# A change to a kernel

A Trainium2 kernel in Tile. Each change is traced through the code before it is run; then its result is given, and at the end why.

## The inputs

From the reference program:

~~~python
D_MODEL = 1024
BATCH = 1
SEQ = 1024
DEPTH = 1
SSD_EXPAND = 2
SSD_D_INNER = SSD_EXPAND * D_MODEL
SSD_HEAD_DIM = 64
SSD_N_HEADS = SSD_D_INNER // SSD_HEAD_DIM
SSD_N_GROUPS = 4
SSD_HEADS_PER_GROUP = SSD_N_HEADS // SSD_N_GROUPS
SSD_D_STATE = 128
SSD_CONV_WIDTH = 4
SSD_CHUNK = 128
SSD_CONV_DIM = SSD_D_INNER + 2 * SSD_N_GROUPS * SSD_D_STATE
DT_MIN = 1e-3
DT_MAX = 1e-1
SC_WIDTH = D_MODEL
SC_CONV_WIDTH = 3
N_BRANCHES = 2
D_FF = 2816
FFN_CONV_WIDTH = 3
EPS = 1e-6
IN_SPLIT_SIZES = (SSD_D_INNER, SSD_CONV_DIM, SSD_N_HEADS,
                  SC_WIDTH, SC_WIDTH, SC_WIDTH, N_BRANCHES * D_MODEL)
D_IN_PROJ = sum(IN_SPLIT_SIZES)
kernel_name = "hybrid_ssd_shortconv_adaln_block"
_drawn_inputs = setup_inputs
def setup_inputs(seed: int = 0) -> dict:
    key = jax.random.key(seed)
    ks = jax.random.split(key, 32)
    f32 = jnp.float32
    def dense(k, fan_in, fan_out, scale=1.0):
        return jax.random.normal(k, (DEPTH, fan_in, fan_out), f32) * (scale * fan_in ** -0.5)
    def gain(k, n):
        return 1.0 + 0.05 * jax.random.normal(k, (DEPTH, n), f32)
    def small(k, shape, s=0.02):
        return s * jax.random.normal(k, shape, f32)
    u = jax.random.uniform(ks[8], (DEPTH, SSD_N_HEADS), f32)
    dt0 = jnp.exp(u * (np.log(DT_MAX) - np.log(DT_MIN)) + np.log(DT_MIN))
    dt_bias = dt0 + jnp.log(-jnp.expm1(-dt0))
    a_log = jnp.log(jax.random.uniform(ks[9], (DEPTH, SSD_N_HEADS), f32, 1.0, 16.0))
    return {
        "x": jax.random.normal(ks[0], (BATCH, SEQ, D_MODEL), f32),
        "c": jax.random.normal(ks[1], (BATCH, D_MODEL), f32),
        "ada_w": dense(ks[2], D_MODEL, 6 * D_MODEL, 0.5),
        "ada_b": small(ks[3], (DEPTH, 6 * D_MODEL)),
        "mix_pre_g": gain(ks[4], D_MODEL),
        "mix_post_g": gain(ks[5], D_MODEL),
        "w_in": dense(ks[6], D_MODEL, D_IN_PROJ),
        "ssd_conv_w": jax.random.normal(ks[7], (DEPTH, SSD_CONV_WIDTH, SSD_CONV_DIM), f32) * SSD_CONV_WIDTH ** -0.5,
        "ssd_conv_b": small(ks[10], (DEPTH, SSD_CONV_DIM)),
        "ssd_dt_bias": dt_bias,
        "ssd_a_log": a_log,
        "ssd_d": 1.0 + 0.1 * jax.random.normal(ks[11], (DEPTH, SSD_N_HEADS), f32),
        "ssd_norm_g": gain(ks[12], SSD_D_INNER),
        "w_ssd_out": dense(ks[13], SSD_D_INNER, D_MODEL),
        "sc_conv_w": jax.random.normal(ks[14], (DEPTH, SC_CONV_WIDTH, SC_WIDTH), f32) * SC_CONV_WIDTH ** -0.5,
        "w_sc_out": dense(ks[15], SC_WIDTH, D_MODEL),
        "w_o": dense(ks[16], D_MODEL, D_MODEL),
        "ffn_pre_g": gain(ks[17], D_MODEL),
        "ffn_post_g": gain(ks[18], D_MODEL),
        "w_up": dense(ks[19], D_MODEL, 2 * D_FF),
        "ffn_conv_w": jax.random.normal(ks[20], (DEPTH, FFN_CONV_WIDTH, 2 * D_FF), f32) * FFN_CONV_WIDTH ** -0.5,
        "ffn_conv_b": small(ks[21], (DEPTH, 2 * D_FF)),
        "w_down": dense(ks[22], D_FF, D_MODEL),
    }
def setup_inputs(seed=0):
    import zlib
    import numpy as np
    out = dict(_drawn_inputs(seed))
    spreads = {}
    factors = {'mix_post_g': 3.4,
     'ssd_conv_b': 8.0,
     'ssd_d': 4.643,
     'ssd_norm_g': 6.223,
     'ffn_pre_g': 2.99,
     'ffn_post_g': 3.975,
     'ffn_conv_b': 7.261}
    for name, (base, spread) in spreads.items():
        noise = np.random.default_rng([zlib.crc32(name.encode()), seed]).standard_normal(out[name].shape)
        drawn = base * np.exp(spread * noise) if base else spread * noise
        out[name] = __import__('jax').numpy.asarray(drawn.astype(out[name].dtype))
    for name, factor in factors.items():
        out[name] = (out[name] * factor).astype(out[name].dtype)
    return out
~~~

## The kernel

This version passes the check below. Parts that the changes do not touch are left out, as marked.

~~~python
from contextlib import ExitStack
import concourse.bass as bass
import concourse.tile as tile
from concourse import mybir
from concourse.masks import make_identity
from concourse._compat import with_exitstack
F32 = mybir.dt.float32
F32R = mybir.dt.float32r
BF16 = mybir.dt.bfloat16
AF = mybir.ActivationFunctionType
ALU = mybir.AluOpType
P = 128
T = 1024
D = 1024
KT = D // P
NG = 4
NCH = 8
DFF = 2816
KF = DFF // P
EPS = 1e-6
# ... lines 21 to 27 left out
def hybrid_kernel(ctx: ExitStack, tc: tile.TileContext, x, pack, ada_w, w_in,
                  w_ssd, w_sc, w_o, w_up, w_down, out):
    nc = tc.nc
    V, S, G, PE, SY = nc.vector, nc.scalar, nc.gpsimd, nc.tensor, nc.sync
    const = ctx.enter_context(tc.tile_pool(name="const", bufs=1))
    rawp = ctx.enter_context(tc.tile_pool(name="rawp", bufs=4))
# ... lines 34 to 36 left out
    small = ctx.enter_context(tc.tile_pool(name="small", bufs=4))
    dram = ctx.enter_context(tc.tile_pool(name="dram", bufs=1, space=bass.MemoryType.DRAM))
    class Scope:
        def __init__(self):
            self.es = ExitStack()
        def pool(self, name, bufs, **kw):
            return self.es.enter_context(tc.tile_pool(name=name, bufs=bufs, **kw))
        def psum(self, name, bufs):
            return self.pool(name, bufs, space=bass.MemoryType.PSUM)
        def close(self):
            self.es.close()
    cur = {}
    def evt(name):
        return ev.tile([P, T], F32, tag="ev", name=name)
    def qt(name):
        return qp.tile([P, 512], F32, tag="q", name=name)
    def bank(name):
        return cur["sp"].tile([P, 512], F32, tag="sp", name=name)
    def double(name):
        return cur["pm"].tile([P, 2, 512], F32, tag="mm", name=name)
    def kept(ins):
        return tc.keep_in_program_order(ins)
    npack = sum(n for _, n in PACK)
    pk = const.tile([P, npack], F32, name="pk")
# ... lines 61 to 63 left out
    for nm, n in PACK:
        cv[nm] = pk[:, off:off + n]
        off += n
    ident = const.tile([P, P], F32, name="ident")
    make_identity(nc, ident)
    ones = const.tile([P, P], F32, name="ones")
# ... lines 70 to 75 stand in the diff
    ysc_d = [dram.tile([P, T], F32, name=f"ysc_d{i}") for i in range(KT)]
    gate_d = [dram.tile([P, T], F32, name=f"gate_d{i}") for i in range(16)]
    f_d = [dram.tile([P, T], F32, name=f"f_d{i}") for i in range(KF)]
    x1_d = [dram.tile([P, D], F32, name=f"x1_d{i}") for i in range(NCH)]
    g_d = dram.tile([P, D], F32, name="g_d")
# ... lines 81 to 91 stand in the diff
        SY.dma_start(raw, src)
        return raw
    def split(src, hi, lo):
        S.copy(hi, src)
        V.tensor_sub(lo, src, hi.bitcast(F32))
    def load_split(src, name):
        raw = load_raw(src, name)
        hi = cur["wp"].tile([P, T], F32R, tag="hi", name=name + "_hi")
        lo = cur["wp"].tile([P, T], F32R, tag="lo", name=name + "_lo")
        split(raw, hi, lo)
        return [(hi[:, k * P:(k + 1) * P], lo[:, k * P:(k + 1) * P]) for k in range(8)]
    def small_split(src, name):
        hi = cur["ws"].tile([P, 512], F32R, tag="whi", name=name + "_hi")
        lo = cur["ws"].tile([P, 512], F32R, tag="wlo", name=name + "_lo")
        split(src, hi, lo)
        return [(hi[:, k * P:(k + 1) * P], lo[:, k * P:(k + 1) * P]) for k in range(4)]
    def gemm_into(ps, A, W):
        n = len(A)
        for k in range(n):
            wh, wl = W[k]
            for th in range(2):
                ah, al = A[k][th]
                PE.matmul(ps[th], wh, ah, start=(k == 0), stop=False)
                PE.matmul(ps[th], wh, al, start=False, stop=False)
            for th in range(2):
                PE.matmul(ps[th], wl, A[k][th][0], start=False, stop=(k == n - 1))
    def gemm(A, W, name):
        ps = cur["pm"].tile([P, 2, 512], F32, tag="mm", name=name)
        gemm_into([ps[:, 0, :], ps[:, 1, :]], A, W)
        return ps.rearrange("p a b -> p (a b)")
    def product(ps, A, W, first):
        for k in range(4):
            wh, wl = W[k]
            ah, al = A[k]
            skip = not first
            PE.matmul(ps, wh, ah, start=(first and k == 0), stop=False, skip_group_check=skip)
# ... lines 128 to 200 stand in the diff
        return pool.tile([P, 512], F32R, tag="sx", name=name)
    def split_act(src, name, pool=None):
        d = (new_act(name + "h", pool), new_act(name + "l", pool))
        split(src, *d)
        return d
# ... lines 206 to 211 stand in the diff
                pc = load_raw(ada_w[k * P:(k + 1) * P, i * D:(i + 1) * D], f"{name}_p{k}")
            for h in range(2):
                if early:
                    src = cur["ws"].tile([P, 512], F32, tag="whi", name=f"{name}_p{k}_{h}")
                    SY.dma_start(src, ada_w[k * P:(k + 1) * P, i * D + h * 512:i * D + h * 512 + 512])
                else:
                    src = pc[:, h * 512:h * 512 + 512]
                if k == 0:
# ... lines 220 to 234 stand in the diff
            r = v
        return r
    def plus_one(r, g):
# ... lines 238 to 247 stand in the diff
            d = qt(f"{name}_d{hf}")
            for j in range(4):
                V.tensor_scalar(d[:, j * P:(j + 1) * P], ident, r[:, hf * 4 + j:hf * 4 + j + 1], None, op0=ALU.mult)
            ds.append(d)
        yield
        ps = double(f"{name}_bc")
        for hf in range(2):
            PE.matmul(ps[:, hf, :], ones, ds[hf], start=True, stop=True)
            sl = slice(hf * 512, hf * 512 + 512)
            if dst is not None:
                S.copy(dst[:, sl], ps[:, hf, :])
            else:
                e = qt(f"{name}_e{hf}")
                S.copy(e, ps[:, hf, :])
# ... lines 262 to 282 stand in the diff
            if engines[k % len(engines)] == "A":
                S.activation(t, ps, AF.Identity, scale=s[:, k:k + 1], bias=b[:, k:k + 1])
            else:
                V.tensor_scalar(t, ps, s[:, k:k + 1], b[:, k:k + 1], op0=ALU.mult, op1=ALU.add)
            yield t
    def build_lower(ts, A, name, alloc, plain=None):
        keep = {"21": [], "s1": []}
        for k, t in enumerate(ts):
            if k < 4:
                keep["21"].append(t)
                if plain is not None:
                    SY.dma_start(a21_d[k], t)
                    plain.append(split_act(t, f"{name}21_{k}", cur["sx"]))
            else:
                A["22"].append(split_act(t, f"{name}22_{k}"))
                u = alloc(f"{name}_ks1_{k}")
                G.tensor_tensor(u, t, keep["21"][k - 4], op=ALU.add)
                keep["s1"].append(u)
        return keep
    def split_s1(A, keep, name):
        A["s1"] = [split_act(t, f"{name}s1_{k}") for k, t in enumerate(keep["s1"])]
    def build_upper(ts, A, keep, name):
        s2, s3, s4 = [], [], []
        for k, t in enumerate(ts):
            if k < 4:
                A["11"].append(split_act(t, f"{name}11_{k}"))
                s2.append(cur["sx"].tile([P, 512], F32, tag="sx", name=f"{name}_s2_{k}"))
                G.tensor_tensor(s2[k], keep["s1"][k], t, op=ALU.subtract)
                s3.append(qt(f"{name}_s3_{k}"))
                V.tensor_sub(s3[k], t, keep["21"][k])
            else:
                A["12"].append(split_act(t, f"{name}12_{k}"))
                V.tensor_sub(t, t, s2[k - 4])
                s4.append(t)
        return s2, s3, s4
    def finish_upper(A, sums, name):
        s2, s3, s4 = sums
        A["s2"] = [split_act(t, f"{name}s2_{k}", None if k < 2 else cur["sx"]) for k, t in enumerate(s2)]
        A["s4"] = [split_act(t, f"{name}s4_{k}", cur["sx"]) for k, t in enumerate(s4)]
        A["s3"] = [split_act(t, f"{name}s3_{k}", cur["sx"]) for k, t in enumerate(s3)]
    def operands():
        return {n: [] for n in ("11", "12", "22", "s1", "s2", "s3", "s4")}
    def pair_scope():
# ... lines 326 to 334 stand in the diff
        xs = []
        for j in range(4):
            i = th * 4 + j
            src = x[i * P:(i + 1) * P, :]
            if th:
                xt = evt(f"x{i}")
# ... lines 341 to 347 stand in the diff
    xs1 = load_x(1)
    s1 = plus_one(ada_chan(1, "sc1", True), "mix_pre_g")
    xs0 = load_x(0)
    sh1 = ada_chan(0, "sh1", True)
    def sxt(name):
        return cur["sx"].tile([P, 512], F32, tag="sx", name=name)
    A1 = operands()
    a21 = []
    keep = build_lower(channels(xs1, 1, s1, sh1, "h", lambda k, n: sxt(n) if k < 4 else qt(n)), A1, "h", sxt, a21)
    split_s1(A1, keep, "h")
    sums = build_upper(channels(xs0, 0, s1, sh1, "h"), A1, keep, "h")
    finish_upper(A1, sums, "h")
# ... lines 360 to 366 stand in the diff
            S.activation(dtv[:, th * 512:th * 512 + 512], pss[th], AF.Identity, bias=cv["dt_bias"])
    def dt_phase():
        nega = const.tile([P, 1], F32, name="nega")
        S.activation(nega, cv["a_log"], AF.Exp)
        V.tensor_scalar(nega, nega, -1.0, None, op0=ALU.mult)
        for th in range(2):
            v = dtv[:, th * 512:th * 512 + 512]
            e = qt(f"dt_e{th}")
            V.scalar_tensor_tensor(e, v, -1.0, v, op0=ALU.mult, op1=ALU.min)
            S.activation(e, e, AF.Exp)
            u = qt(f"dt_u{th}")
            V.tensor_scalar(u, e, 1.0, None, op0=ALU.add)
            l = qt(f"dt_l{th}")
            S.activation(l, u, AF.Ln)
            V.tensor_scalar(v, v, 0.0, None, op0=ALU.max)
            V.tensor_add(v, v, l)
            V.scalar_tensor_tensor(e, u, -1.0, e, op0=ALU.add, op1=ALU.subtract)
# ... lines 384 to 386 left out
            a = qt(f"dt_a{th}")
            V.tensor_scalar(a, v, nega, None, op0=ALU.mult)
            cs = qt(f"dt_cs{th}")
            for c in range(4):
                sl = slice(c * P, (c + 1) * P)
                V.tensor_tensor_scan(cs[:, sl], ones, a[:, sl], 0.0, op0=ALU.mult, op1=ALU.add)
            SY.dma_start(acs_d[th * 4:th * 4 + 4].rearrange("c h l -> h c l"),
                         cs[0:32, :].rearrange("h (c l) -> h c l", c=4))
            st = qt(f"dt_st{th}")
            V.tensor_copy(st[0:32, :], cs[0:32, :])
            V.tensor_copy(st[32:64, :], v[32:64, :])
            S.copy(st[64:96, :], cs[64:96, :])
            for c in range(4):
                sl = slice(c * P, (c + 1) * P)
                S.activation(st[96:128, sl], cs[96:128, sl], AF.Exp, scale=-1.0,
                             bias=cs[96:128, c * P + P - 1:c * P + P])
# ... lines 403 to 416 stand in the diff
            w = cv["ssd_w"][:, t * 4:t * 4 + 4]
            v = evt(f"xv{t}")
            S.activation(v, u, AF.Identity, scale=w[:, 3:4], bias=cv["ssd_b"][:, t:t + 1])
            for k in (2, 1, 0):
                s = 3 - k
                V.scalar_tensor_tensor(v[:, s:], u[:, :T - s], w[:, k:k + 1], v[:, s:], op0=ALU.mult, op1=ALU.add)
# ... lines 423 to 429 stand in the diff
    for g in range(NG):
        for j in range(0, 6, 2):
            xbc_pair(g, j)
        if g == 0:
            sts = list(dt_phase())
        for j in range(0, 4, 2):
            z_pair(g, j)
        if g == 1:
# ... lines 438 to 443 stand in the diff
    cur["pm"] = pss.psum("pm", 2)
    cur["sp"] = pss.psum("sp", 4)
    for k in range(4):
        t = qt(f"a21r{k}")
        SY.dma_start(t, a21_d[k])
        a21[k] = split_act(t, f"a21b_{k}")
    A1p = [(A1["11"][k], a21[k]) for k in range(4)] + [(A1["12"][k], A1["22"][k]) for k in range(4)]
    ph = Scope()
    ld = ph.pool("ld", 2)
    sw = ph.pool("sw", 1)
    mask = sw.tile([P, P], F32, name="mask")
    G.memset(mask, 1.0)
    G.affine_select(out=mask, in_=mask, pattern=[[1, P]], base=0, channel_multiplier=-1,
                    compare_op=ALU.is_ge, fill=0.0)
    def bc(ap, n):
        return ap.unsqueeze(2).to_broadcast([P, ap.shape[1], n])
    pend = []
    late = []
    def ssd_norm():
# ... lines 463 to 469 stand in the diff
    def ssd_late():
        rs, pn, y2, yo, g, c = late.pop(0)
        kept(PE.matmul(pn[:, 0:P], ones, rs, start=True, stop=True))
        V.tensor_tensor(y2, y2, pn[:, 0:P].unsqueeze(1).to_broadcast([P, 4, P]), op=ALU.mult)
        if c % 2 == 1:
            SY.dma_start(y_d[g][:, :, (c - 1) * P:(c + 1) * P], yo)
    def ssd_group(g):
        state = None
        xb = zt = yo = None
        for c in range(NCH):
            nm = f"{g}_{c}"
            if c % 2 == 0:
                tsl = slice(c * P, c * P + 256)
                xb = ld.tile([P, 6, 256], F32, tag="xb", name=f"xb{nm}")
                SY.dma_start(xb, xbc_d[g][:, :, tsl])
                zt = ld.tile([P, 4, 256], F32, tag="zt", name=f"zt{nm}")
                SY.dma_start(zt, z_d[g][:, :, tsl])
                yo = ld.tile([P, 4, 256], F32, tag="yo", name=f"yo{nm}")
            cs = slice((c % 2) * P, (c % 2) * P + P)
            hs = slice(g * 8, g * 8 + 8)
            E = ld.tile([P, 8, P], F32, tag="E", name=f"E{nm}")
            SY.dma_start(E.rearrange("p h l -> p (h l)"),
                         acs_d[c, hs, :].rearrange("h l -> (h l)").partition_broadcast(P))
            if c > 0:
                Cs = sw.tile([P, 8, P], F32, tag="Cs", name=f"Cs{nm}", bufs=2)
                S.activation(Cs, E, AF.Exp)
                V.tensor_tensor(Cs, Cs, xb[:, 5, cs].unsqueeze(1).to_broadcast([P, 8, P]), op=ALU.mult)
            if c < NCH - 1 and c > 0:
                cd = small.tile([P, 8], F32, tag="cd", name=f"cd{nm}")
                S.activation(cd, E[:, :, P - 1], AF.Exp)
# ... lines 500 to 519 left out
            V.tensor_tensor(E, E, sm.unsqueeze(1).to_broadcast([P, 8, P]), op=ALU.mult)
            yield
            pt = bank(f"y{nm}")
            for j in range(4):
                def ymm(o, lhs, rhs, first, last):
                    return PE.matmul(pt[o * 64:o * 64 + 64, j * P:j * P + P], lhs[:, 2 * j + o, :], rhs[:, 2 * j + o, :],
                                     start=first, stop=last)
                for o in range(2):
                    ins = ymm(o, xdt, E, True, c == 0)
                if c > 0:
                    for o in range(2):
                        ins = ymm(o, state, Cs, False, True)
            tc.keep_in_program_order(ins)
            if c < NCH - 1:
                pst = bank(f"st{nm}")
                PE.matmul(pst, Bt, xw.rearrange("p h d -> p (h d)"), start=True, stop=True)
                pst = pst.rearrange("p (h d) -> p h d", h=8)
                ns = sw.tile([P, 8, 64], F32, tag="state", name=f"state{nm}", bufs=2)
                if c > 0:
                    G.tensor_tensor(ns, state, bc(cd, 64), op=ALU.mult)
                    V.tensor_tensor(ns, pst, ns, op=ALU.add)
                else:
                    S.copy(ns, pst)
                state = ns
            if late:
                ssd_late()
            if pend:
                ssd_norm()
            y2 = yo[:, :, cs]
            for i in range(4):
                V.scalar_tensor_tensor(yo[:, i, cs], xb[:, i, cs], cv["ssd_d"][:, g * 4 + i:g * 4 + i + 1],
# ... lines 551 to 557 stand in the diff
    def sc_tile(i):
        W = load_split(w_in[41 + i * 3], f"wsc{i}")
        pc = gemm(A1p, W, f"scc{i}")
        ct = evt(f"sct{i}")
        S.copy(ct, pc)
        yield
        W = load_split(w_in[41 + i * 3 + 1], f"wsh{i}")
        ph = gemm(A1p, W, f"sch{i}")
        V.tensor_tensor(ct, ph, ct, op=ALU.mult)
        w = cv["sc_w"][:, i * 3:i * 3 + 3]
        u = evt(f"scu{i}")
        S.activation(u, ct, AF.Copy, scale=w[:, 2:3])
        for k in (1, 0):
            s = 2 - k
            V.scalar_tensor_tensor(u[:, s:], ct[:, :T - s], w[:, k:k + 1], u[:, s:], op0=ALU.mult, op1=ALU.add)
        yield
        W = load_split(w_in[41 + i * 3 + 2], f"wsb{i}")
        pb = gemm(A1p, W, f"scb{i}")
        V.tensor_tensor(u, pb, u, op=ALU.mult)
        SY.dma_start(ysc_d[i], u)
        yield
    def gate_tile(i):
        W = load_split(w_in[65 + i], f"wg{i}")
        ps = gemm(A1p, W, f"gps{i}")
        u = evt(f"gu{i}")
        S.activation(u, ps, AF.Tanh, scale=0.5)
        SY.dma_start(gate_d[i], u)
        yield
    def projections():
        for i in range(8):
            yield from sc_tile(i)
# ... lines 589 to 593 left out
        for _ in ssd_group(g):
# ... lines 595 to 601 left out
    for _ in proj:
# ... lines 603 to 605 left out
    pss = Scope()
    cur["pm"] = pss.psum("pm4", 4)
    cur["sp"] = None
    ph = Scope()
    gp = ph.pool("gp", 1)
    b2 = ph.pool("b2", 27)
    G1 = gp.tile([P, D], F32, name="G1")
    def slot(pool, name):
        if pool is act:
            return act.tile([P, 512], F32R, tag="act", name=name)
        return pool.tile([P, 512], F32R, tag="b2", name=name)
    def reload_split(src, g, pool, name):
        t = qt(name + "_r")
        SY.dma_start(t, src)
        d = (slot(pool, name + "h"), slot(pool, name + "l"))
        if g is None:
            split(t, *d)
        else:
            S.activation(d[0], t, AF.Copy, scale=g)
            V.scalar_tensor_tensor(d[1], t, g, d[0].bitcast(F32), op0=ALU.mult, op1=ALU.subtract)
        return d
    def mm3(ps, A, W, k, n):
        (ah, al), (wh, wl) = A, W
        PE.matmul(ps, wh, ah, start=(k == 0), stop=False)
        PE.matmul(ps, wh, al, start=False, stop=False)
        return PE.matmul(ps, wl, ah, start=False, stop=(k == n - 1))
    def branch_loads(th):
        tsl = slice(th * 512, th * 512 + 512)
        Ay = [reload_split(y_d[k // 4][:, k % 4, tsl], cv["norm_g"][:, k:k + 1], b2 if k < 13 else act, f"y{th}_{k}")
              for k in range(16)]
# ... lines 636 to 642 stand in the diff
            gts = []
            for o in range(2):
                gt = qt(f"gt{th}_{i}_{o}")
                SY.dma_start(gt, gate_d[2 * i + o][:, tsl])
# ... lines 647 to 656 stand in the diff
                V.scalar_tensor_tensor(gts[o], gts[o], 1.0, ps[:, o, :], op0=ALU.add, op1=ALU.mult)
            V.tensor_add(gts[0], gts[0], gts[1])
            pool = act if i < 7 or th == 0 else b2
            d = (slot(pool, f"mix{th}_{i}h"), slot(pool, f"mix{th}_{i}l"))
# ... lines 661 to 669 stand in the diff
            (mh, ml), (wh, wl) = mix[k], W[k]
            js = slice(j * P, (j + 1) * P)
            ps = pss_[j]
            for oh in range(2):
                os = slice(oh * 512, oh * 512 + 512)
                PE.matmul(ps[:, oh, :], mh[:, js], wh[:, os], start=(k == 0), stop=False)
                PE.matmul(ps[:, oh, :], mh[:, js], wl[:, os], start=False, stop=False)
            for oh in range(2):
                os = slice(oh * 512, oh * 512 + 512)
                PE.matmul(ps[:, oh, :], ml[:, js], wh[:, os], start=False, stop=(k == KT - 1))
        for k in range(KT):
            raw = load_raw(w_o[k * P:(k + 1) * P, :], f"wo{th}_{k}")
            wh = cur["wp"].tile([P, T], F32R, tag="hi", name=f"woh{th}_{k}")
# ... lines 683 to 709 stand in the diff
        return ts
# ... lines 711 to 733 stand in the diff
            t = qt(f"h2r{k}")
            ins = SY.dma_start(t, h2_d[k])
            tc.add_manual_dep(ins.ins, done[0].ins.name,
                              mybir.DependencyInfo(mybir.DependencyClass.Sync, mybir.DependencyReason.DATA),
                              reason="after the branches")
            yield t
    A2 = operands()
# ... lines 741 to 754 stand in the diff
            w = cv["ffn_w"][:, t * 3:t * 3 + 3]
            v = evt(f"uv{i}_{j}")
            S.activation(v, us[j], AF.Identity, scale=w[:, 2:3], bias=cv["ffn_b"][:, t:t + 1])
            for k in (1, 0):
                s = 2 - k
                V.scalar_tensor_tensor(v[:, s:], us[j][:, :T - s], w[:, k:k + 1], v[:, s:], op0=ALU.mult, op1=ALU.add)
            if j == 0:
                S.activation(v, v, AF.Silu)
            vs.append(v)
# ... lines 764 to 769 stand in the diff
    gp = ph.pool("gp", 1)
    cur["sp"] = ph.psum("b8", 8)
    G2 = gp.tile([P, D], F32, name="G2")
    SY.dma_start(G2, g_d)
    LAST = 5
    def down_mm(pss, op, j, k):
        fh, fl, wh, wl = op
        js = slice(j * P, (j + 1) * P)
        for oh in range(2):
            os = slice(oh * 512, oh * 512 + 512)
            PE.matmul(pss[j][oh], fh[:, js], wh[:, os], start=(k == 0), stop=False)
            PE.matmul(pss[j][oh], fh[:, js], wl[:, os], start=False, stop=False)
        for oh in range(2):
            os = slice(oh * 512, oh * 512 + 512)
            PE.matmul(pss[j][oh], fl[:, js], wh[:, os], start=False, stop=(k == KF - 1))
    for th in range(2):
        pss = [[bank(f"dps{th}_{j}_{oh}") for oh in range(2)] for j in range(4)]
        ops = []
        for k in range(KF):
            raw = qt(f"fr{th}_{k}")
            SY.dma_start(raw, f_d[k][:, th * 512:th * 512 + 512])
            fh = new_act(f"fh{th}_{k}")
            if k % 2:
                fl = fa.tile([P, 512], F32R, tag="fa", name=f"fl{th}_{k}")
            else:
                fl = new_act(f"fl{th}_{k}")
            split(raw, fh, fl)
            wr = load_raw(w_down[k * P:(k + 1) * P, :], f"wd{th}_{k}")
            wh = wd.tile([P, T], F32R, tag="hi", name=f"wd_hi{th}_{k}")
            wl = wd.tile([P, T], F32R, tag="lo", name=f"wd_lo{th}_{k}")
            split(wr, wh, wl)
            ops.append((fh, fl, wh, wl))
            if k < KF - LAST:
                for j in range(4):
                    down_mm(pss, ops[k], j, k)
        for j in range(4):
            i = th * 4 + j
            for k in range(KF - LAST, KF):
                down_mm(pss, ops[k], j, k)
            xt = load_raw(x1_d[i], f"x1r{i}")
# ... lines 810 to 816 stand in the diff
    ph.close()
def _layout(a):
    import numpy as np
    def g(n):
        return np.asarray(a[n])
    def cm(v):
        return v.reshape(-1, P).T
    xbc0, dt0, b0, c0, h0, g0 = 2048, 5120, 5152, 6176, 7200, 8224
    w = g("w_in")[0]
# ... lines 826 to 838 left out
    w_in = np.concatenate([tiles(wdt, [0]), tiles(w, cols)])
    ws = g("w_ssd_out")[0]
    oc = [i * P for i in range(8)]
    w_ssd = np.concatenate([tiles(ws[:1024], oc), tiles(ws[1024:], oc)])
    w_sc = tiles(g("w_sc_out")[0], oc)
    w_up = tiles(g("w_up")[0], [j * DFF + i * P for i in range(KF) for j in range(2)])
# ... lines 845 to 876 left out
def kernel(**inputs):
# ... lines 878 to 881 left out
    for name, a in zip(_NAMES, _layout(inputs)):
        arrays[f"in_{name}_dram"] = a
        args.append(nc.dram_tensor(f"in_{name}_dram", a.shape, mybir.dt.from_np(a.dtype), kind="ExternalInput").ap())
    args.append(nc.dram_tensor("out_0_dram", (1, T, D), F32, kind="ExternalOutput").ap())
# ... lines 886 to 889 left out
~~~

## The check

Each version is built for the chip and then run in the instruction-level simulator with its race detector on. The run must end, and the outputs must be finite and agree with the reference within bounds. A version can fail by a data race, a semaphore race, a deadlock, NaN or inf, wrong values, a read of memory that it has not written, or a refusal by the build. The simulator fills memory that was never written with NaN and refuses most reads of bytes that still belong to an earlier tile. Tile gives a tile its slot at its first write; tiles of one tag take their slots in the order in which the code first writes them, while other ready work may be reordered; a deadlock over slots is found when the kernel is built.

## Change 1, to the kernel above

~~~diff
--- before.py
+++ after.py
@@ -70,6 +70,8 @@
     G.memset(ones, 1.0)
     nhalf = const.tile([P, 1], F32, name="nhalf")
     G.memset(nhalf, -0.5)
+    epst = const.tile([P, 1], F32, name="epst")
+    G.memset(epst, EPS)
     xbc_d = [dram.tile([P, 6, T], F32, name=f"xbc_d{g}") for g in range(NG)]
     z_d = [dram.tile([P, 4, T], F32, name=f"z_d{g}") for g in range(NG)]
     y_d = [dram.tile([P, 4, T], F32, name=f"y_d{g}") for g in range(NG)]
@@ -81,11 +83,13 @@
     h2_d = [dram.tile([P, 512], F32, name=f"h2_d{k}") for k in range(KT)]
     a21_d = [dram.tile([P, 512], F32, name=f"a21_d{k}") for k in range(4)]
     acs_d = dram.tile([NCH, 32, P], F32, name="acs_d")
-    def rstd_from(ss, n, name):
-        m = small.tile([P, 1], F32, tag="ms", name=name + "_m")
-        V.tensor_scalar(m, ss, 1.0 / n, EPS, op0=ALU.mult, op1=ALU.add)
+    def rstd_from(ms, name, ready=False):
         r = small.tile([P, 1], F32, tag="rstd", name=name)
-        G.tensor_tensor(r, m, nhalf, op=ALU.pow)
+        if not ready:
+            m = small.tile([P, 1], F32, tag="ms", name=name + "_m")
+            G.tensor_tensor(m, ms, epst, op=ALU.add)
+            ms = m
+        G.tensor_tensor(r, ms, nhalf, op=ALU.pow)
         return r
     def load_raw(src, name):
         raw = rawp.tile([P, T], F32, tag="raw", name=name + "_raw")
@@ -128,73 +132,85 @@
             PE.matmul(ps, wh, al, start=False, stop=False, skip_group_check=skip)
             ins = PE.matmul(ps, wl, ah, start=False, stop=(k == 3), skip_group_check=skip)
         return ins
-    last = [None]
-    def pair_early(A, src0, src1, name):
-        st = {}
-        r0 = load_raw(src0, name + "_0")
-        r1 = load_raw(src1, name + "_1")
-        b11, b21, b12, b22 = r0[:, 0:512], r0[:, 512:T], r1[:, 0:512], r1[:, 512:T]
-        t1, w1 = sub_split(b12, b11, name + "_t1")
-        t2, st["w2"] = sub_split(b22, t1, name + "_t2")
-        _, w4 = sub_split(b21, t2, name + "_t4")
-        st["p5"] = bank(name + "_p5")
-        product(st["p5"], A["s1"], w1, True)
-        st["q5"] = qt(name + "_q5")
-        S.copy(st["q5"], st["p5"])
-        p4 = bank(name + "_p4")
-        product(p4, A["22"], w4, True)
-        st["q4"] = qt(name + "_q4")
-        S.copy(st["q4"], p4)
-        st["r"] = (r0, r1)
-        return st
-    def sub_split(a, b, name):
-        t = cur["ws"].tile([P, 512], F32, tag="t", name=name, bufs=3)
-        V.tensor_sub(t, a, b)
-        return t, small_split(t, name)
-    def pair(A, src0, src1, name, st=None):
-        r0, r1 = st["r"] if st else (load_raw(src0, name + "_0"), load_raw(src1, name + "_1"))
-        b11, b21, b12, b22 = r0[:, 0:512], r0[:, 512:T], r1[:, 0:512], r1[:, 512:T]
-        w11 = small_split(b11, name + "_b11")
-        w21 = small_split(b21, name + "_b21")
-        if st:
-            w2, p5 = st["w2"], st["p5"]
-        else:
-            t1, w1 = sub_split(b12, b11, name + "_t1")
-            t2, w2 = sub_split(b22, t1, name + "_t2")
-        w22 = small_split(b22, name + "_b22")
-        _, w3 = sub_split(b22, b12, name + "_t3")
-        if not st:
-            _, w4 = sub_split(b21, t2, name + "_t4")
-        p1 = bank(name + "_p1")
-        p2 = bank(name + "_p2")
-        if not st:
-            p5 = bank(name + "_p5")
-        u0 = evt(name + "_u0")
-        u1 = evt(name + "_u1")
-        product(p1, A["11"], w11, True)
-        q1 = qt(name + "_q1")
-        S.copy(q1, p1)
-        product(p2, A["12"], w21, True)
-        V.tensor_tensor(u0[:, 0:512], p2, q1, op=ALU.add)
-        if st:
-            q5 = st["q5"]
-        else:
-            product(p5, A["s1"], w1, True)
-            q5 = qt(name + "_q5")
-            S.copy(q5, p5)
-        product(p1, A["s2"], w2, False)
-        q6 = qt(name + "_q6")
-        S.copy(q6, p1)
-        product(p5, A["s4"], w22, False)
-        V.tensor_tensor(u1[:, 0:512], p5, q6, op=ALU.add)
-        last[0] = product(p1, A["s3"], w3, False)
-        V.tensor_tensor(u1[:, 512:T], p1, q5, op=ALU.add)
-        if st:
-            V.tensor_tensor(u0[:, 512:T], p1, st["q4"], op=ALU.add)
-        else:
-            last[0] = product(p1, A["22"], w4, False)
-            S.copy(u0[:, 512:T], p1)
-        return u0, u1
+    last = [None, None]
+    class Pair:
+        def __init__(self, A, src0, src1, name, raws=None):
+            self.A, self.name = A, name
+            r0, r1 = raws or (load_raw(src0, name + "_0"), load_raw(src1, name + "_1"))
+            self.src = {"11": r0[:, 0:512], "21": r0[:, 512:T], "12": r1[:, 0:512], "22": r1[:, 512:T]}
+            self.W, self.q = {}, {}
+            self.d = self.e = self.u = None
+        def block(self, key):
+            if key not in self.src:
+                x, y = {"t1": ("12", "11"), "t2": ("22", "t1"), "t3": ("22", "12"), "t4": ("21", "t2")}[key]
+                x, y = self.block(x), self.block(y)
+                t = cur["ws"].tile([P, 512], F32, tag="t", name=f"{self.name}_{key}", bufs=3)
+                V.tensor_sub(t, x, y)
+                self.src[key] = t
+            return self.src[key]
+        def weights(self, *keys):
+            for key in keys:
+                if key not in self.W:
+                    self.W[key] = small_split(self.block(key), f"{self.name}_{key}")
+        def forget(self):
+            for key in ("t1", "t2"):
+                self.src.pop(key, None)
+        def main(self, i):
+            if self.d is None:
+                self.d = double(self.name + "_p")
+            return self.d[:, i, :]
+        def side(self, i):
+            if self.e is None:
+                self.e = double(self.name + "_s")
+            return self.e[:, i, :]
+        def out(self, o, h):
+            if self.u is None:
+                self.u = evt(self.name + "_u0"), evt(self.name + "_u1")
+            return self.u[o][:, h * 512:h * 512 + 512]
+        def keep(self, key, ps):
+            self.q[key] = qt(f"{self.name}_q{key}")
+            S.copy(self.q[key], ps)
+        def mul(self, ps, a, key, first):
+            self.weights(key)
+            ins = product(ps, self.A[a], self.W[key], first)
+            last[0] = ins
+        def p1(self):
+            if "1" not in self.q:
+                self.mul(self.main(0), "11", "11", True)
+                self.keep("1", self.main(0))
+        def p2(self):
+            self.mul(self.side(0), "12", "21", True)
+            V.tensor_tensor(self.out(0, 0), self.side(0), self.q["1"], op=ALU.add)
+        def p4(self):
+            self.mul(self.side(1), "22", "t4", True)
+            self.keep("4", self.side(1))
+            self.e = None
+        def p5(self):
+            if "5" not in self.q:
+                self.mul(self.main(1), "s1", "t1", True)
+                self.keep("5", self.main(1))
+        def finish(self, with_p2=True):
+            if with_p2:
+                self.weights("11", "21", "t1", "t2", "22", "t3")
+                self.p1()
+                self.p2()
+            else:
+                self.weights("t1", "t2", "22", "t3")
+            if "4" not in self.q:
+                self.weights("t4")
+            self.p5()
+            self.mul(self.main(0), "s2", "t2", False)
+            self.keep("6", self.main(0))
+            self.mul(self.main(1), "s4", "22", False)
+            V.tensor_tensor(self.out(1, 0), self.main(1), self.q["6"], op=ALU.add)
+            self.mul(self.main(0), "s3", "t3", False)
+            V.tensor_tensor(self.out(1, 1), self.main(0), self.q["5"], op=ALU.add)
+            if "4" in self.q:
+                V.tensor_tensor(self.out(0, 1), self.main(0), self.q["4"], op=ALU.add)
+            else:
+                self.mul(self.main(0), "22", "t4", False)
+                last[1] = S.copy(self.out(0, 1), self.main(0))
+            return self.u
     def new_act(name, pool=None):
         if pool is None:
             return act.tile([P, 512], F32R, tag="act", name=name)
@@ -206,6 +222,7 @@
     csil = const.tile([P, 8], F32, name="csil")
     S.activation(csil, cv["c"], AF.Silu)
     def ada_steps(i, name, early=False):
+        r = const.tile([P, 8], F32, name=name + "_c")
         acc = [qt(f"{name}_acc{h}") for h in range(2)]
         for k in range(KT):
             if not early:
@@ -220,15 +237,13 @@
                     V.tensor_scalar(acc[h], src, csil[:, 0:1], None, op0=ALU.mult)
                 else:
                     V.scalar_tensor_tensor(acc[h], src, csil[:, k:k + 1], acc[h], op0=ALU.mult, op1=ALU.add)
-        r = const.tile([P, 8], F32, name=name + "_c")
-        yield r
-        if early:
-            ps = cur["ax"].tile([P, 512], F32, tag="ax", name=name + "_ps")
-        else:
-            ps = double(name + "_ps")[:, 0, :]
+            if k % 2:
+                yield r
+        ps = double(name + "_ps")[:, 0, :]
         for j in range(KT):
             PE.matmul(ps[:, j:j + 1], acc[j // 4][:, (j % 4) * P:(j % 4 + 1) * P], ones[:, 0:1], start=True, stop=True)
         V.tensor_add(r, ps[:, 0:8], cv["ada_b"][:, i * 8:(i + 1) * 8])
+        yield r
     def ada_chan(i, name, early=False):
         r = None
         for v in ada_steps(i, name, early):
@@ -238,10 +253,8 @@
         V.scalar_tensor_tensor(r, r, 1.0, cv[g], op0=ALU.add, op1=ALU.mult)
         return r
     def ada_gate(i, g, name, dst=None, dram_dst=None):
-        steps = ada_steps(i, name)
-        r = next(steps)
-        yield
-        next(steps, None)
+        for r in ada_steps(i, name):
+            yield
         V.tensor_mul(r, r, cv[g])
         ds = []
         for hf in range(2):
@@ -262,21 +275,18 @@
                 SY.dma_start(dram_dst[:, sl], e)
         yield
     junk = const.tile([P, D], BF16, name="junk")
-    def sumsq(src, name, keep=False):
+    def meansq(src, name, keep=False):
         ss = small.tile([P, 1], F32, tag="ss", name=name)
-        ins = S.activation(junk, src, AF.Square, accum_out=ss)
+        ins = S.activation(junk, src, AF.Square, scale=D ** -0.5, accum_out=ss)
         if keep:
             kept(ins)
         return ss
     def channels(tiles, th, s, b, name, alloc=None, engines="A"):
         dbl = None
         for k in range(KT):
-            if cur["sp"] is not None:
-                ps = bank(f"{name}_t{th}_{k}")
-            else:
-                if k % 2 == 0:
-                    dbl = double(f"{name}_t{th}_{k}")
-                ps = dbl[:, k % 2, :]
+            if k % 2 == 0:
+                dbl = double(f"{name}_t{th}_{k}")
+            ps = dbl[:, k % 2, :]
             for j in range(4):
                 PE.transpose(ps[:, j * P:(j + 1) * P], tiles[j][:, k * P:(k + 1) * P], ident)
             t = (alloc or (lambda k, n: qt(n)))(k, f"{name}_a{th}_{k}")
@@ -326,9 +336,9 @@
         ph = Scope()
         cur["sx"] = ph.pool("sx", 20)
         cur["ws"] = ph.pool("ws", 7)
-        cur["sp"] = ph.psum("b7", 7)
-        cur["ax"] = ph.psum("ax", 1)
         return ph
+    pss = Scope()
+    cur["pm"] = pss.psum("pm0", 4)
     ph = pair_scope()
     tokS = const.tile([P, NCH, 4, 32], F32, name="tokS")
     def load_x(th):
@@ -341,7 +351,7 @@
                 SY.dma_start(xt, src)
             else:
                 xt = load_raw(src, f"x{i}")
-            r = rstd_from(sumsq(xt, f"xss{i}"), D, f"xr{i}")
+            r = rstd_from(meansq(xt, f"xss{i}"), f"xr{i}")
             V.tensor_scalar(xt, xt, r, None, op0=ALU.mult)
             xs.append(xt)
         return xs
@@ -360,7 +370,8 @@
     def dt_gemm():
         raw = load_raw(w_in[0], "wdt")
         W = small_split(raw[:, 0:512], "wdt0") + small_split(raw[:, 512:T], "wdt1")
-        pss = [bank("dtps0"), bank("dtps1")]
+        d = double("dtps")
+        pss = [d[:, 0, :], d[:, 1, :]]
         Ap = [(A1["11"][k], a21[k]) for k in range(4)] + [(A1["12"][k], A1["22"][k]) for k in range(4)]
         gemm_into(pss, Ap, W)
         for th in range(2):
@@ -403,14 +414,14 @@
             yield st
     def dt_finish(sts):
         for th in range(2):
-            ps = bank(f"tokps{th}")
+            ps = double(f"tokps{th}")[:, 0, :]
             for j in range(4):
                 tc.keep_in_program_order(PE.transpose(ps[:, j * P:(j + 1) * P], sts[th][:, j * P:(j + 1) * P], ident))
             V.tensor_copy(tokS[:, th * 4:th * 4 + 4], ps.rearrange("p (c q h) -> p c q h", c=4, q=4))
     dtv = evt("dtv")
     dt_gemm()
     def xbc_pair(g, j):
-        us = pair(A1, w_in[1 + g * 10 + j], w_in[1 + g * 10 + j + 1], f"x{g}_{j}")
+        us = Pair(A1, w_in[1 + g * 10 + j], w_in[1 + g * 10 + j + 1], f"x{g}_{j}").finish()
         for o in range(2):
             u = us[o]
             t = g * 6 + j + o
@@ -423,7 +434,7 @@
             S.activation(v, v, AF.Silu)
             SY.dma_start(xbc_d[g][:, j + o, :], v)
     def z_pair(g, j):
-        us = pair(A1, w_in[1 + g * 10 + 6 + j], w_in[1 + g * 10 + 7 + j], f"z{g}_{j}")
+        us = Pair(A1, w_in[1 + g * 10 + 6 + j], w_in[1 + g * 10 + 7 + j], f"z{g}_{j}").finish()
         for o in range(2):
             S.activation(us[o], us[o], AF.Silu)
             SY.dma_start(z_d[g][:, j + o, :], us[o])
@@ -438,6 +449,7 @@
             tc.keep_in_program_order(last[0])
             dt_finish(sts)
     ph.close()
+    pss.close()
     wps = Scope()
     cur["wp"] = wps.pool("wp", 2)
     pss = Scope()
@@ -463,7 +475,9 @@
         sq, y2, nm, yo, g, c = pend.pop(0)
         pn = bank(f"nrm{nm}")
         kept(PE.matmul(pn[:, P:P + 1], sq[:, 0, :], ones[:, 0:1], start=True, stop=True))
-        r = rstd_from(pn[:, P:P + 1], 512, f"yr{nm}")
+        ms = small.tile([P, 1], F32, tag="ms", name=f"ym{nm}")
+        V.tensor_scalar(ms, pn[:, P:P + 1], EPS, None, op0=ALU.add)
+        r = rstd_from(ms, f"yr{nm}", True)
         rs = sw.tile([P, P], F32, tag="rs", name=f"rs{nm}")
         V.tensor_scalar(rs, ident, r, None, op0=ALU.mult)
         late.append((rs, pn, y2, yo, g, c))
@@ -551,7 +565,7 @@
                                        pt[:, i * P:(i + 1) * P], op0=ALU.mult, op1=ALU.add)
             V.tensor_tensor(y2, y2, zt[:, :, cs], op=ALU.mult)
             sq = sw.tile([P, 4, P], F32, tag="sq", name=f"sq{nm}")
-            S.activation(sq, y2, AF.Square)
+            S.activation(sq, y2, AF.Square, scale=512 ** -0.5)
             V.tensor_tensor(sq[:, 0:2, :], sq[:, 0:2, :], sq[:, 2:4, :], op=ALU.add)
             V.tensor_tensor(sq[:, 0, :], sq[:, 0, :], sq[:, 1, :], op=ALU.add)
             pend.append((sq, y2, nm, yo, g, c))
@@ -636,7 +650,9 @@
         As = [reload_split(ysc_d[k][:, tsl], None, act, f"ys{th}_{k}") for k in range(KT)]
         return Ay, As
     done = {}
-    def branches(th, Ay, As, extra):
+    def branch_weights(th, i, h):
+        return load_split(w_ssd[h * 8 + i], f"wy{th}_{i}_{h}")
+    def branches(th, Ay, As, extra, first=()):
         tsl = slice(th * 512, th * 512 + 512)
         mix = []
         for i in range(KT):
@@ -647,10 +663,12 @@
                 gts.append(gt)
             ps = double(f"bps{th}_{i}")
             for h in range(2):
-                W = load_split(w_ssd[h * 8 + i], f"wy{th}_{i}_{h}")
+                W = first[h] if i == 0 and h < len(first) else branch_weights(th, i, h)
+                next(extra, None)
                 for k in range(8):
                     mm3(ps[:, 0, :], Ay[h * 8 + k], W[k], h * 8 + k, 16)
             W = load_split(w_sc[i], f"ws{th}_{i}")
+            next(extra, None)
             for k in range(8):
                 done[th] = mm3(ps[:, 1, :], As[k], W[k], k, 8)
             for o in range(2):
@@ -661,9 +679,10 @@
             S.activation(d[0], gts[0], AF.Copy, scale=0.5)
             V.scalar_tensor_tensor(d[1], gts[0], 0.5, d[0].bitcast(F32), op0=ALU.mult, op1=ALU.subtract)
             mix.append(d)
-            next(extra, None)
+        for _ in extra:
+            pass
         return mix
-    def out_half(th, mix):
+    def out_half(th, mix, last_k, ahead=None):
         pss_ = [double(f"ops{th}_{j}") for j in range(4)]
         W = []
         def mm(j, k):
@@ -683,27 +702,29 @@
             wl = cur["wp"].tile([P, T], F32R, tag="lo", name=f"wol{th}_{k}")
             split(raw, wh, wl)
             W.append((wh, wl))
-            if k < KT - 2:
+            if k < KT - last_k:
                 for j in range(4):
                     mm(j, k)
+        if ahead:
+            ahead()
         ts, xts, rs = [], [], []
         def second(j):
             i = th * 4 + j
             t = ts[j]
             V.scalar_tensor_tensor(t, t, rs[j], xts[j], op0=ALU.mult, op1=ALU.add)
             SY.dma_start(x1_d[i], t)
-            r2 = rstd_from(sumsq(t, f"o2s{i}", True), D, f"o2r{i}")
+            r2 = rstd_from(meansq(t, f"o2s{i}", True), f"o2r{i}")
             V.tensor_scalar(t, t, r2, None, op0=ALU.mult)
         for j in range(4):
             i = th * 4 + j
-            for k in (KT - 2, KT - 1):
+            for k in range(KT - last_k, KT):
                 mm(j, k)
             xts.append(load_raw(x[i * P:(i + 1) * P, :], f"xr{i}"))
             pf = pss_[j].rearrange("p a b -> p (a b)")
             ts.append(evt(f"ot{i}"))
-            ss = sumsq(pf, f"oss{i}", True)
+            ss = meansq(pf, f"oss{i}", True)
             V.tensor_tensor(ts[j], pf, G1, op=ALU.mult)
-            rs.append(rstd_from(ss, D, f"or{i}"))
+            rs.append(rstd_from(ss, f"or{i}"))
             if j:
                 second(j - 1)
         second(3)
@@ -711,23 +732,24 @@
     def mod_steps():
         yield from ada_gate(2, "mix_post_g", "gt1", dst=G1)
         for nm, i in (("sc2", 4), ("sh2", 3)):
-            steps = ada_steps(i, nm)
-            mod2[nm] = next(steps)
-            yield
-            next(steps, None)
+            for mod2[nm] in ada_steps(i, nm):
+                yield
             if nm == "sc2":
                 plus_one(mod2[nm], "ffn_pre_g")
-            yield
     def late_steps(xn):
         yield
         for k, t in enumerate(channels(xn, 1, mod2["sc2"], mod2["sh2"], "f")):
             SY.dma_start(h2_d[k], t)
+            if k % 2:
+                yield
         yield from ada_gate(5, "ffn_post_g", "gt2", dram_dst=g_d)
     mod2 = {}
     m1 = branches(1, *branch_loads(1), mod_steps())
-    xn = out_half(1, m1)
-    m0 = branches(0, *branch_loads(0), late_steps(xn))
-    xn = out_half(0, m0)
+    first = []
+    xn = out_half(1, m1, 1, lambda: first.extend(branch_weights(0, 0, h) for h in range(1)))
+    m0 = branches(0, *branch_loads(0), late_steps(xn), first)
+    raws = []
+    xn = out_half(0, m0, 2, lambda: raws.extend(load_raw(w_up[i], f"u0_{i}") for i in range(2)))
     s2, sh2 = mod2["sc2"], mod2["sh2"]
     def lower():
         for k in range(KT):
@@ -741,14 +763,20 @@
     keep = build_lower(lower(), A2, "f", lambda n: act.tile([P, 512], F32, tag="act", name=n))
     split_s1(A2, keep, "f")
     ph.close()
-    pss.close()
     wps.close()
     ph = pair_scope()
-    early = [pair_early(A2, w_up[2 * i], w_up[2 * i + 1], f"u{i}") for i in range(2)]
-    sums = build_upper(channels(xn, 0, s2, sh2, "f", engines="AV"), A2, keep, "f")
+    def start(i, raws=None):
+        p = Pair(A2, w_up[2 * i], w_up[2 * i + 1], f"u{i}", raws)
+        if i < 2:
+            p.weights("t1", "t2", "t4")
+            p.p5()
+            p.p4()
+        return p
+    early = [start(0, raws), start(1)]
+    sums = build_upper(channels(xn, 0, s2, sh2, "f"), A2, keep, "f")
     finish_upper(A2, sums, "f")
     for i in range(KF):
-        us = pair(A2, w_up[2 * i], w_up[2 * i + 1], f"u{i}", early[i] if i < 2 else None)
+        us = (early[i] if i < 2 else start(i)).finish()
         vs = []
         for j in range(2):
             t = j * KF + i
@@ -764,6 +792,7 @@
         V.tensor_mul(vs[0], vs[0], vs[1])
         SY.dma_start(f_d[i], vs[0])
     ph.close()
+    pss.close()
     ph = Scope()
     wd = ph.pool("wd", 5)
     fa = ph.pool("fa", 14)
@@ -810,7 +839,7 @@
             t = evt(f"dt{i}")
             S.copy(t[:, 0:512], pss[j][0])
             V.tensor_copy(t[:, 512:T], pss[j][1])
-            r = rstd_from(sumsq(t, f"dss{i}"), D, f"dr{i}")
+            r = rstd_from(meansq(t, f"dss{i}"), f"dr{i}")
             V.scalar_tensor_tensor(t, t, r, G2, op0=ALU.mult, op1=ALU.mult)
             V.tensor_add(t, t, xt)
             SY.dma_start(out[0, i * P:(i + 1) * P, :], t)
~~~

### Trace

1. Hunks in order.
   - Constants: a new `epst` tile [P,1].
   - `rstd_from`: takes a mean square; tags `ms` and `rstd`.
   - `pair`/`pair_early` become `Pair`: tag `mm` doubles replace banks; tags `t`, `whi`, `wlo`, `q`, `ev` stay.
   - `ada_steps`/`ada_gate`: yields between weight rows.
   - `sumsq` becomes `meansq` with a scale; `channels` uses doubles only.
   - Phase 1: PSUM pool `pm0` of 4 doubles; `dt_gemm` and `dt_finish` take doubles; `pss.close()` is added.
   - SSD norm: scale 512 ** -0.5, `ms` from VectorE.
   - `branches`: `next(extra)` three times per tile, plus `first`. `out_half`: `last_k`, `ahead`.
   - FFN: `pss` stays open over the pair phase, prefetched `raws`, `start`; later `pss.close()`.

2. Norm arithmetic. Square with scale 1024 ** -0.5 = 1/32 gives x*x/1024, and the accumulator sums 1024 of them: the mean. GpSimd adds `epst`, memset to `EPS` at the top, then raises to `nhalf`. All operands are [P,1] SBUF, so the rule against GpSimd in PSUM is kept. Could GpSimd meet PSUM in `ssd_norm`? `pn[:, P:P + 1]` is read by `V.tensor_scalar(ms, ..., EPS, ...)` into SBUF, and `ready=True` skips the add. Four squares of 128 columns are added and 128 partitions summed by `ones`: 512 terms each divided by 512. The values equal the old ones up to rounding.

3. PSUM totals. A double is 2*512*4 = 4096 B, two banks. `pm0` holds 4, so 8 banks; it closes before `pm` 2 doubles + `sp` 4 banks = 8. `pm4` holds 8 banks through the FFN pairs, and `pss.close()` precedes `b8` with 8. No pool is added beside `pm4`, since `pair_scope` lost its `b7` and `ax`. Does anything still call `bank` in phase 1, where `cur["sp"]` is unset? `dt_gemm`, `dt_finish`, `channels` and the ada code all call `double`, and the printed `bank` calls lie in SSD or the down projection.

4. `Pair` algebra for a normal pair. `main(0)` starts with 11*11, kept as q1. `side(0)` takes 12*21, added to q1 in `out(0, 0)`. `main(1)` starts with s1*t1, kept as q5. `main(0)` adds s2*t2, kept as q6. `main(1)` adds s4*22, plus q6 gives `out(1, 0)`. `main(0)` adds s3*t3, plus q5 gives `out(1, 1)`. `main(0)` adds 22*t4 and is copied to `out(0, 1)`. This matches the removed code term for term, and all four 512-column pieces of u0, u1 are written before use.

5. Written bits. Could a start in one half clear the other half's sum? The Trainium skill page on PSUM states that the first matmul of a group clears bits over its own 2 KiB bank on the quadrants written. `main(0)` and `main(1)` are different banks of one double, and `side(0)` and `side(1)` are different banks too. Accumulation after the ScalarE copy finds the bits set, so it adds. The question closes there.

6. Early pairs, i = 0 and 1. `weights("t1","t2","t4")` makes three `t` tiles (3 slots) and three `whi`/`wlo` pairs; two pairs make 6 of 7 slots. `p5` writes `main(1)` and q5; `p4` writes `side(1)` and q4 and sets `self.e = None`. Operands: `A2["s1"]` and `A2["22"]` are filled by `build_lower` and `split_s1`. In `finish`, "5" is in `q`, so `p5` is skipped and s4*22 adds onto the standing sum; "4" in `q` selects the addition of q4. t1, t2 are already in `W`, so no recycled `t` tile is read; t3 comes from raw blocks. Between them, two doubles (d0, d1) are held and two remain for `channels` and the sides: no cycle. For `whi`, the four keys of `finish` (11, 21, 22, t3) take the seventh slot and those freed by `p5` and `p4`.

7. Tag `t` in a normal pair: t1, t2, t3, then t4 into t1's slot. t1's last readers are the t2 subtraction and its own split, both issued earlier. t2 is still in its slot for `t4 = 21 - t2`.

8. Raw slots. `rawp` has 4. In `out_half(0)`, `ahead` holds w_up[0] and w_up[1]. Is a cycle formed with `xts`? j=0 loads xr0, j=1 loads xr1: full. Then `second(0)` reads xr0 and frees it for j=2; `second(1)` frees xr1 for j=3. Nothing in `second` needs a raw slot. `start(0, raws)` uses the two tiles, and `start(1)` loads two after xr2, xr3 are done. `lower()` loads into `q`, not `raw`.

9. `wp` slots, 2 of each tag. In `out_half(1)`, `last_k=1`: k = 0..6 are multiplied in the loop, 7 after. Slots hold wo7 and the prefetched `first[0]`, whose slot is wo6's, freed by mm(3,6), which precedes. Then `branches(0)` uses `first[0]` at i=0, h=0; h=1 fails `h < len(first)` and loads its own into wo7's slot. In `out_half(0)`, `last_k=2` keeps two weights and `ahead` takes no `wp` tile. Every k runs once, stop falls on k=7.

10. Generators. `ada_steps` yields after k = 1, 3, 5, 7 and after the add. `ada_gate` exhausts it before `V.tensor_mul(r, r, cv[g])`, so r is written. `for mod2[nm] in ada_steps(...)` binds the same tile and ends before `plus_one`. mod_steps yields 7 + 5 + 5 = 17 against 24 calls, and the final `for _ in extra` drains any rest, so G1 and `mod2` are ready in code order before `out_half`. In `late_steps` the double is suspended only after its odd half; 4 doubles serve it, `bps` and the gate. h2_d is stored before `lower` reads it.

11. `q` slots: acc tiles live across `gts`. The `qp` size is left out; live at once are 2 acc, 2 ds or e and 2 gts, while the FFN start holds four early tiles and four s3 beside the s4 tiles, so the need is likely no larger. Each of these is released by operations needing no later `q` tile.

12. Close order: `wps.close()` now comes while `pss`, opened after it, stays open. One holds SBUF, the other PSUM; within SBUF the order is `ph`, then `wps`, still nested, and within PSUM `pm4` is alone. Whether the builder demands one order across spaces is not shown by the printed lines. SBUF growth is one [P,1] tile, padded to 32 B.

13. `last[0]` is set by each `mul`, so at g == 1 it is the final product of the last z pair, as before; tokps doubles then wait only for earlier pairs.

14. Weighing: no wrong sum, unfilled read or slot cycle appeared. The riskiest access is the delayed accumulation onto `main(1)` of an early pair across the other pair and `channels`. The double is held by its later reads, and `if "5" not in self.q` keeps it from restarting. The remaining doubt is the close order and the unseen `q` size. The forecast is a pass.

Verdict before the run: it passes the check (chance of passing: 80 in 100).

### Result

The version passed the check.

## Why change 1 passed

A near version deadlocked:

~~~text
DeadlockException: Deadlock detected!
Tile f_t0_0_11480 (needed by I-11481, InstMatmult from kernel.py::290) is waiting for a slot of tag 'mm' of pool 'pm4' (bufs=4); all of that tag's slots are held by u0_p_11398, u0_s_11413, u1_p_11450, u1_s_11465.
Tile u3_0_raw_11979 (needed by I-11980, InstDMACopy from kernel.py::96) is waiting for a slot of tag 'raw' of pool 'rawp' (bufs=4); all of that tag's slots are held by u1_0_raw_11428, u1_1_raw_11430, u2_0_raw_11830, u2_1_raw_11832.
[cut]
~~~

From that version to this one:

~~~diff
--- before.py
+++ after.py
@@ -185,4 +185,5 @@
             self.mul(self.side(1), "22", "t4", True)
             self.keep("4", self.side(1))
+            self.e = None
         def p5(self):
             if "5" not in self.q:
~~~

The tightest place is the 4-slot tag `mm` of `pm4`, from the two early pairs to the first `finish()`. Each `start(i)` with `i < 2` takes one double in `p5` through `main(1)` and one in `p4` through `side(1)`. `channels(xn, 0, ...)` must then get a double before any `finish()` runs.

The main double has to stay, because `finish` adds s4 by 22 onto `main(1)`. The side double need not: `self.keep("4", self.side(1))` has copied its product to a `q` tile. `self.e = None` drops the handle, so `p2` in `finish` takes a new double and the old one's last reader is that copy. Two slots stay held and two serve `channels`.

Without the line, `p2` reuses the same tile, so each side double lives until `finish`. The near version's message shows this: `f_t0_0_11480` waits while `u0_p`, `u0_s`, `u1_p` and `u1_s` hold all four slots. The products of `finish` need the operands that `channels` would supply, which closes the cycle. The second wait, on tag `raw`, is likely a consequence, since pairs 0 and 1 never finish.

The rule that a tile keeps its slot until its last access, with 4 slots for the tag, comes from the message and the code.

On a chip. No chip run of this version is shown, and a pass in the simulator leaves that open.

The trace in hindsight. The forecast was right. Step 6 decided it: it quoted `self.e = None` and counted two doubles held and two free.

Step 11 is false in "Each of these is released by operations needing no later `q` tile". The early `q4` tile is last read by the sum into `out(0, 1)`, and `q5` by the sum into `out(1, 1)`. Both come after `finish` has taken `q` tiles for `keep("1")` and `keep("6")`.

Step 11 also rested on the left-out size of `qp`, and step 12 left open whether `wps` may close while `pss` stays open. The passing build settles both for this version.

To carry over. When work is started early on a tag with few PSUM slots, count the tiles whose last access lies beyond the next allocation of that tag. A handle kept for later reuse holds its slot even after its result has been copied out.
